# Scheduling hints: pinned order for the weight-sum instructions, and per-tile reuse waits for the merge, output-projection and second-norm pools

A Trainium2 kernel in Tile, reviewed for correctness before it was run.

## The reference

~~~python
import jax
import jax.numpy as jnp
from jax import lax
import numpy as np
D_MODEL = 1024
BATCH = 1
SEQ = 1024
DEPTH = 1
N_META = 16
CHUNK = 128
PAD = CHUNK - N_META
RET_HEADS = 4
RET_QK_DIM = 128
RET_V_DIM = 256
RET_QK = RET_HEADS * RET_QK_DIM
RET_V = RET_HEADS * RET_V_DIM
SSD_D_INNER = 2 * D_MODEL
SSD_HEAD_DIM = 64
SSD_HEADS = SSD_D_INNER // SSD_HEAD_DIM
SSD_GROUPS = 4
SSD_HPG = SSD_HEADS // SSD_GROUPS
SSD_STATE = 128
SSD_CONV = 3
SSD_XBC = SSD_D_INNER + 2 * SSD_GROUPS * SSD_STATE
D_FF = 2816
FFN_CONV = 3
EPS = 1e-6
ROPE_BASE = 10000.0
IN_SIZES = (RET_QK, RET_QK, RET_V, RET_V, SSD_D_INNER, SSD_XBC, SSD_HEADS, SSD_HEADS, D_MODEL, D_MODEL)
D_IN = sum(IN_SIZES)
kernel_name = 'hybrid_retnet_ssd_encoder_block'
def _split(t, sizes):
    out = []
    start = 0
    for s in sizes:
        out.append(t[..., start:start + s])
        start += s
    return out
def rms_norm(x, w):
    x32 = x.astype(jnp.float32)
    y = x32 * lax.rsqrt(jnp.mean(x32 * x32, axis=-1, keepdims=True) + EPS)
    return y.astype(x.dtype) * w
def group_rms_norm(x, w, groups):
    shp = x.shape
    xg = x.reshape(shp[:-1] + (groups, shp[-1] // groups)).astype(jnp.float32)
    y = xg * lax.rsqrt(jnp.mean(xg * xg, axis=-1, keepdims=True) + EPS)
    return y.reshape(shp).astype(x.dtype) * w
def head_group_norm(y):
    y32 = y.astype(jnp.float32)
    mu = jnp.mean(y32, axis=-1, keepdims=True)
    var = jnp.mean(jnp.square(y32 - mu), axis=-1, keepdims=True)
    return ((y32 - mu) * lax.rsqrt(var + EPS)).astype(y.dtype)
def dw_conv_centred(x, w, b):
    k = w.shape[0]
    y = lax.conv_general_dilated(x, w[:, None, :], window_strides=(1,), padding=[(k // 2, k // 2)],
                                 dimension_numbers=('NWC', 'WIO', 'NWC'), feature_group_count=x.shape[-1])
    return y + b
def rotary(x, pos):
    half = x.shape[-1] // 2
    inv = ROPE_BASE ** (-jnp.arange(half, dtype=jnp.float32) / half)
    ang = pos.astype(jnp.float32)[:, None] * inv[None, :]
    cos = jnp.cos(ang)[None, :, None, :].astype(x.dtype)
    sin = jnp.sin(ang)[None, :, None, :].astype(x.dtype)
    x1, x2 = x[..., :half], x[..., half:]
    return jnp.concatenate([x1 * cos - x2 * sin, x1 * sin + x2 * cos], axis=-1)
def pad_front(t):
    return jnp.pad(t, ((0, 0), (PAD, 0)) + ((0, 0),) * (t.ndim - 2))
def to_chunks(t):
    return t.reshape((t.shape[0], t.shape[1] // CHUNK, CHUNK) + t.shape[2:])
def from_chunks(t):
    return t.reshape((t.shape[0], t.shape[1] * CHUNK) + t.shape[3:])
def flip_seq(t):
    return jnp.flip(t, axis=1)
def exclusive_chunk_scan(states, decays):
    s = jnp.moveaxis(states, 1, 0)
    d = jnp.moveaxis(decays, 1, 0)
    def step(carry, sd):
        s_n, d_n = sd
        return carry * d_n + s_n, carry
    _, prev = lax.scan(step, jnp.zeros_like(s[0]), (s, d))
    return jnp.moveaxis(prev, 0, 1)
def retention_intra(qc, kc, vc, log_gamma):
    pos = jnp.arange(CHUNK, dtype=jnp.float32)
    dist = jnp.abs(pos[:, None] - pos[None, :])
    dmat = jnp.exp(log_gamma[:, None, None] * dist[None]).astype(qc.dtype)
    s = jnp.einsum('bnlhd,bnshd->bnhls', qc, kc) * dmat
    return jnp.einsum('bnhls,bnshe->bnlhe', s, vc)
def retention_cross_forward(qc, kc, vc, log_gamma):
    pos = jnp.arange(CHUNK, dtype=jnp.float32)
    k_dec = jnp.exp((CHUNK - 1 - pos)[:, None] * log_gamma[None, :]).astype(kc.dtype)
    q_dec = jnp.exp((pos + 1)[:, None] * log_gamma[None, :]).astype(qc.dtype)
    states = jnp.einsum('bnshd,sh,bnshe->bnhde', kc, k_dec, vc)
    b, n = states.shape[:2]
    chunk_dec = jnp.broadcast_to(jnp.exp(CHUNK * log_gamma).astype(states.dtype)[None, None, :, None, None],
                                 (b, n, RET_HEADS, 1, 1))
    prev = exclusive_chunk_scan(states, chunk_dec)
    return jnp.einsum('bnlhd,lh,bnhde->bnlhe', qc, q_dec, prev)
def bidirectional_retention(q, k, v, log_gamma):
    qc, kc, vc = to_chunks(q), to_chunks(k), to_chunks(v)
    y = retention_intra(qc, kc, vc, log_gamma) + retention_cross_forward(qc, kc, vc, log_gamma)
    qr, kr, vr = to_chunks(flip_seq(q)), to_chunks(flip_seq(k)), to_chunks(flip_seq(v))
    y_back = flip_seq(from_chunks(retention_cross_forward(qr, kr, vr, log_gamma)))
    return from_chunks(y) + y_back
def ssd_scan_forward(x, dt, a, bm, cm):
    b, lp = x.shape[:2]
    n = lp // CHUNK
    xd = (x * dt[..., None]).reshape(b, n, CHUNK, SSD_GROUPS, SSD_HPG, SSD_HEAD_DIM)
    acs = jnp.cumsum((dt * a).astype(jnp.float32).reshape(b, n, CHUNK, SSD_GROUPS, SSD_HPG), axis=2)
    bc = to_chunks(bm)
    cc = to_chunks(cm)
    diff = acs[:, :, :, None] - acs[:, :, None, :]
    tri = jnp.tril(jnp.ones((CHUNK, CHUNK), dtype=bool))[:, :, None, None]
    lmat = jnp.exp(jnp.where(tri, diff, -jnp.inf)).astype(x.dtype)
    cb = jnp.einsum('bclgn,bcsgn->bclsg', cc, bc)
    y_intra = jnp.einsum('bclsgh,bcsghp->bclghp', cb[..., None] * lmat, xd)
    decay_end = jnp.exp(acs[:, :, -1:] - acs).astype(x.dtype)
    states = jnp.einsum('bcsgn,bcsgh,bcsghp->bcghpn', bc, decay_end, xd)
    chunk_dec = jnp.exp(acs[:, :, -1]).astype(x.dtype)[..., None, None]
    prev = exclusive_chunk_scan(states, chunk_dec)
    y_off = jnp.einsum('bclgn,bclgh,bcghpn->bclghp', cc, jnp.exp(acs).astype(x.dtype), prev)
    return (y_intra + y_off).reshape(b, lp, SSD_HEADS, SSD_HEAD_DIM)
def hybrid_layer(h, pos, norm_mix_w, w_in, ret_gn_w, w_ret_out, w_ssd_conv, b_ssd_conv,
                 dt_bias_f, dt_bias_b, a_log_f, a_log_b, d_skip, ssd_norm_w, w_ssd_out, w_out,
                 norm_ffn_w, w_ffn_up, w_ffn_conv, b_ffn_conv, w_ffn_down):
    b, l, _ = h.shape
    u = rms_norm(h, norm_mix_w)
    proj = u @ w_in
    q, k, v, g_ret, z, xbc, dt_f, dt_b, gate_ret, gate_ssd = _split(proj, IN_SIZES)
    log_gamma = jnp.log(1.0 - 2.0 ** (-5.0 - jnp.arange(RET_HEADS, dtype=jnp.float32)))
    q = rotary(q.reshape(b, l, RET_HEADS, RET_QK_DIM), pos)
    k = rotary(k.reshape(b, l, RET_HEADS, RET_QK_DIM), pos) * (RET_QK_DIM ** -0.5)
    v = v.reshape(b, l, RET_HEADS, RET_V_DIM)
    y_ret = bidirectional_retention(pad_front(q), pad_front(k), pad_front(v), log_gamma)[:, PAD:]
    y_ret = head_group_norm(y_ret).reshape(b, l, RET_V) * ret_gn_w
    y_ret = (jax.nn.silu(g_ret) * y_ret) @ w_ret_out
    xbc = jax.nn.silu(dw_conv_centred(xbc, w_ssd_conv, b_ssd_conv))
    xs, bm, cm = _split(xbc, (SSD_D_INNER, SSD_GROUPS * SSD_STATE, SSD_GROUPS * SSD_STATE))
    xs = xs.reshape(b, l, SSD_HEADS, SSD_HEAD_DIM)
    bm = bm.reshape(b, l, SSD_GROUPS, SSD_STATE)
    cm = cm.reshape(b, l, SSD_GROUPS, SSD_STATE)
    dtf = jax.nn.softplus(dt_f + dt_bias_f)
    dtb = jax.nn.softplus(dt_b + dt_bias_b)
    a_f = -jnp.exp(a_log_f.astype(jnp.float32))
    a_b = -jnp.exp(a_log_b.astype(jnp.float32))
    xp, bp, cp = pad_front(xs), pad_front(bm), pad_front(cm)
    y_f = ssd_scan_forward(xp, pad_front(dtf), a_f, bp, cp)
    y_b = flip_seq(ssd_scan_forward(flip_seq(xp), flip_seq(pad_front(dtb)), a_b, flip_seq(bp), flip_seq(cp)))
    y = (y_f + y_b)[:, PAD:] + xs * d_skip[:, None]
    y = y.reshape(b, l, SSD_D_INNER) * jax.nn.silu(z)
    y_ssd = group_rms_norm(y, ssd_norm_w, SSD_GROUPS) @ w_ssd_out
    merged = jax.nn.sigmoid(gate_ret) * y_ret + jax.nn.sigmoid(gate_ssd) * y_ssd
    h = h + merged @ w_out
    f = dw_conv_centred(rms_norm(h, norm_ffn_w) @ w_ffn_up, w_ffn_conv, b_ffn_conv)
    fg, fu = _split(f, (D_FF, D_FF))
    return h + (jax.nn.silu(fg) * fu) @ w_ffn_down
def setup_inputs(seed: int = 0) -> dict:
    key = jax.random.key(seed)
    ks = jax.random.split(key, 24)
    f32 = jnp.float32
    def nrm(k, shape, scale):
        return jax.random.normal(k, shape, f32) * scale
    dt0 = jnp.exp(jax.random.uniform(ks[8], (2, DEPTH, SSD_HEADS), f32, minval=np.log(1e-3), maxval=np.log(1e-1)))
    dt_bias = dt0 + jnp.log(-jnp.expm1(-dt0))
    a_log = jnp.log(jax.random.uniform(ks[9], (2, DEPTH, SSD_HEADS), f32, minval=1.0, maxval=16.0))
    return {
        'x': nrm(ks[0], (BATCH, SEQ, D_MODEL), 1.0),
        'meta_tokens': nrm(ks[1], (N_META, D_MODEL), 1.0),
        'norm_mix_w': 1.0 + nrm(ks[2], (DEPTH, D_MODEL), 0.02),
        'w_in': nrm(ks[3], (DEPTH, D_MODEL, D_IN), D_MODEL ** -0.5),
        'ret_gn_w': 1.0 + nrm(ks[4], (DEPTH, RET_V), 0.02),
        'w_ret_out': nrm(ks[5], (DEPTH, RET_V, D_MODEL), RET_V ** -0.5),
        'w_ssd_conv': nrm(ks[6], (DEPTH, SSD_CONV, SSD_XBC), SSD_CONV ** -0.5),
        'b_ssd_conv': nrm(ks[7], (DEPTH, SSD_XBC), 0.02),
        'dt_bias_f': dt_bias[0],
        'dt_bias_b': dt_bias[1],
        'a_log_f': a_log[0],
        'a_log_b': a_log[1],
        'd_skip': 1.0 + nrm(ks[10], (DEPTH, SSD_HEADS), 0.02),
        'ssd_norm_w': 1.0 + nrm(ks[11], (DEPTH, SSD_D_INNER), 0.02),
        'w_ssd_out': nrm(ks[12], (DEPTH, SSD_D_INNER, D_MODEL), SSD_D_INNER ** -0.5),
        'w_out': nrm(ks[13], (DEPTH, D_MODEL, D_MODEL), D_MODEL ** -0.5),
        'norm_ffn_w': 1.0 + nrm(ks[14], (DEPTH, D_MODEL), 0.02),
        'w_ffn_up': nrm(ks[15], (DEPTH, D_MODEL, 2 * D_FF), D_MODEL ** -0.5),
        'w_ffn_conv': nrm(ks[16], (DEPTH, FFN_CONV, 2 * D_FF), FFN_CONV ** -0.5),
        'b_ffn_conv': nrm(ks[17], (DEPTH, 2 * D_FF), 0.02),
        'w_ffn_down': nrm(ks[18], (DEPTH, D_FF, D_MODEL), D_FF ** -0.5),
        'final_norm_w': 1.0 + nrm(ks[19], (D_MODEL,), 0.02),
    }
def reference(x, meta_tokens, norm_mix_w, w_in, ret_gn_w, w_ret_out, w_ssd_conv, b_ssd_conv,
              dt_bias_f, dt_bias_b, a_log_f, a_log_b, d_skip, ssd_norm_w, w_ssd_out, w_out,
              norm_ffn_w, w_ffn_up, w_ffn_conv, b_ffn_conv, w_ffn_down, final_norm_w):
    b = x.shape[0]
    meta = jnp.broadcast_to(meta_tokens[None].astype(x.dtype), (b, N_META, D_MODEL))
    h = jnp.concatenate([meta, x], axis=1)
    pos = jnp.arange(h.shape[1])
    for i in range(DEPTH):
        h = hybrid_layer(h, pos, norm_mix_w[i], w_in[i], ret_gn_w[i], w_ret_out[i], w_ssd_conv[i], b_ssd_conv[i],
                         dt_bias_f[i], dt_bias_b[i], a_log_f[i], a_log_b[i], d_skip[i], ssd_norm_w[i], w_ssd_out[i],
                         w_out[i], norm_ffn_w[i], w_ffn_up[i], w_ffn_conv[i], b_ffn_conv[i], w_ffn_down[i])
    h = rms_norm(h, final_norm_w)
    return h[:, N_META:]
_first_inputs = setup_inputs
def setup_inputs(seed=0):
    import zlib
    import numpy as np
    out = dict(_first_inputs(seed))
    spreads = {}
    factors = {'norm_mix_w': 2.805,
     'ret_gn_w': 8.0,
     'b_ssd_conv': 3.437,
     'd_skip': 8.0,
     'ssd_norm_w': 5.653,
     'norm_ffn_w': 4.355,
     'b_ffn_conv': 4.444,
     'final_norm_w': 2.837}
    for name, (base, spread) in spreads.items():
        noise = np.random.default_rng([zlib.crc32(name.encode()), seed]).standard_normal(out[name].shape)
        drawn = base * np.exp(spread * noise) if base else spread * noise
        out[name] = jnp.asarray(drawn.astype(out[name].dtype))
    for name, factor in factors.items():
        out[name] = (out[name] * factor).astype(out[name].dtype)
    return out
_narrow_inputs = setup_inputs
def setup_inputs(seed=0):
    out = dict(_narrow_inputs(seed))
    wider = {'b_ssd_conv': 4.85, 'd_skip': 12.0, 'ssd_norm_w': 7.22, 'final_norm_w': 3.2}
    for name, times in wider.items():
        mean = out[name].mean()
        out[name] = (mean + times * (out[name] - mean)).astype(out[name].dtype)
    return out
_drawn_inputs = setup_inputs
def setup_inputs(seed=0):
    import zlib
    import numpy as np
    out = dict(_drawn_inputs(seed))
    spreads = {}
    factors = {'d_skip': 5.492}
    for name, (base, spread) in spreads.items():
        noise = np.random.default_rng([zlib.crc32(name.encode()), seed]).standard_normal(out[name].shape)
        drawn = base * np.exp(spread * noise) if base else spread * noise
        out[name] = jnp.asarray(drawn.astype(out[name].dtype))
    for name, factor in factors.items():
        out[name] = (out[name] * factor).astype(out[name].dtype)
    return out
~~~

## The kernel before

This version passed the check below.

Parts that the change does not touch are left out, as marked.

~~~python
from contextlib import ExitStack
import numpy as np
import concourse.bass as bass
import concourse.tile as tile
from concourse import mybir
F32 = mybir.dt.float32
F32R = mybir.dt.float32r
U32 = mybir.dt.uint32
AF = mybir.ActivationFunctionType
ALU = mybir.AluOpType
PSUM = bass.MemoryType.PSUM
DRAM = bass.MemoryType.DRAM
P = 128
D = 1024
SEQ = 1024
NMETA = 16
L = SEQ + NMETA
CH = 128
NC = 1 + SEQ // CH
KT = D // P
HR = 4
G = 4
HG = 8
HD = 64
DFF = 2816
NF = DFF // P
EPS = 1e-6
T0 = NMETA - 2
NB = L - T0
BLK_A = [(0, 348), (348, 346), (694, 346)]
BLK_U = [(0, 144), (144, 256), (400, 304), (704, 336)]
BLK_B = [(0, 342), (342, 342), (684, 342)]
RND = [((0, 256), 256), ((512, 770), 258)]
RB = [((0, 256), (256, 256)), ((512, 258), (770, 256))]
PARTS = [(0, 4), (4, 4), (8, 4), (12, 4), (16, 3), (19, 3)]
_VEC = {}
# ... lines 37 to 41 left out
NVEC = _n
_CST = {}
# ... lines 44 to 47 left out
NCST = _n
# ... lines 49 to 74 left out
def hybrid_kernel(ctx, tc, t):
    nc = tc.nc
    wp = ctx.enter_context(tc.tile_pool(name="wp", bufs=2))
    cp = ctx.enter_context(tc.tile_pool(name="cp", bufs=1))
    ev = ctx.enter_context(tc.tile_pool(name="ev", bufs=2))
    dr = ctx.enter_context(tc.tile_pool(name="dr", bufs=1, space=DRAM))
    pd = ctx.enter_context(tc.tile_pool(name="pd", bufs=3, space=PSUM))
    pm = ctx.enter_context(tc.tile_pool(name="pm", bufs=5, space=PSUM))
    vec = cp.tile([P, NVEC], F32, name="vec")
    cst = cp.tile([P, NCST], F32, name="cst")
# ... lines 85 to 92 left out
    eps = cp.tile([P, 1], F32, name="eps")
    nc.gpsimd.memset(eps, EPS)
    warm = cp.tile([P, 1], F32, name="warm")
    mhalf = cp.tile([P, 1], F32, name="mhalf")
    nc.gpsimd.memset(mhalf, -0.5)
    nc.scalar.activation(warm, eps, AF.Sqrt)
    vdt = cp.tile([P, 2], F32, name="vdt")
    def wload(src, n=1024):
        raw = wp.tile([P, 1024], F32, name="wraw", tag="wraw", bufs=2)
        nc.sync.dma_start(out=raw[:, :n], in_=src)
        hi = wp.tile([P, 1024], F32R, name="whi", tag="whi", bufs=3)
        lo = wp.tile([P, 1024], F32R, name="wlo", tag="wlo", bufs=3)
# ... lines 105 to 113 left out
    def fm(hi, lo, bh, bl, nk, t0, n, m=P, off=0):
        ps = pd.tile([P, 512], F32, name="psd", tag="psd")
# ... lines 116 to 118 left out
    def split(pool, src, n, name, bufs):
        hi = pool.tile([P, n], F32R, name=name + "h", tag=name + "h", bufs=bufs)
        lo = pool.tile([P, n], F32R, name=name + "l", tag=name + "l", bufs=bufs)
# ... lines 122 to 125 left out
    up = phA.enter_context(tc.tile_pool(name="up", bufs=1, side="right"))
    uh = up.tile([P, KT, L], F32R, name="uh")
    ul = up.tile([P, KT, L], F32R, name="ul")
# ... lines 129 to 131 left out
    cv = cv_es.enter_context(tc.tile_pool(name="cv", bufs=1, side="right"))
    um = cv.tile([P, KT, 48], F32R, name="um")
    z_d = [[dr.tile([cst_len(c), 512], F32, name=f"z_{g}_{c}", tag=f"z_{g}_{c}") for c in range(NC)] for g in range(G)]
    yb_d = [[dr.tile([cst_len(c), 512], F32, name=f"yb_{g}_{c}", tag=f"yb_{g}_{c}") for c in range(NC - 1)] for g in range(G)]
    row_d = [[dr.tile([2, HG, cst_len(c)], F32, name=f"row_{g}_{c}", tag=f"row_{g}_{c}") for c in range(NC)] for g in range(G)]
    dec_d = dr.tile([P, 5], F32, name="dec_d", tag="dec_d")
    ys_d = [dr.tile([P, 4, NB], F32, name=f"ys_{g}", tag=f"ys_{g}") for g in range(G)]
    yr_d = [dr.tile([P, 2, NB], F32, name=f"yr_{h}", tag=f"yr_{h}") for h in range(HR)]
    gate_d = [dr.tile([P, NB], F32, name=f"gate_{i}", tag=f"gate_{i}") for i in range(16)]
    h2_d = dr.tile([P, KT, NB], F32, name="h2_d", tag="h2_d")
    act_d = [dr.tile([P, SEQ], F32, name=f"act_{j}", tag=f"act_{j}") for j in range(NF)]
    ws_d = [dr.tile([P, 2, 1024], F32, name=f"ws_{j}", tag=f"ws_{j}") for j in range(NF)]
    xp_es = ExitStack()
    xp = xp_es.enter_context(tc.tile_pool(name="xp", bufs=1, side="right"))
    UN = max(n for _, n in BLK_U)
    xt = [xp.tile([P, KT, n], F32, name=f"xt{b}", tag=f"xt{b}") for b, (_, n) in enumerate(BLK_U)]
# ... lines 148 to 151 left out
    def u_sum(b):
        t0, n = BLK_U[b]
        ps = pm.tile([P, 512], F32, name="psn", tag="psm")
        for i in range(2):
            sq = xp.tile([P, 4, n], F32, name="sq", tag="sq", bufs=2)
# ... lines 157 to 160 left out
        rs = xp.tile([P, UN], F32, name="rs", tag="rs", bufs=2)
# ... lines 162 to 164 left out
    def u_block(b):
        t0, n = BLK_U[b]
        rs = urs[b]
        for i in range(2):
            uf = xp.tile([P, 4, n], F32, name="uf", tag="uf", bufs=2)
# ... lines 170 to 180 left out
    def tm(w, c, ps=None):
        s, n = cst_start(c), cst_len(c)
        if ps is None:
            ps = pd.tile([P, 512], F32, name="psd", tag="psd")
        if c == 0:
# ... lines 186 to 189 left out
            lo = ev.tile([P, 348], F32, name="tlo", tag="ev", bufs=2)
# ... lines 191 to 198 left out
    def z_steps(g):
        steps = []
        w = zw[g]
        def one(j, c):
            def f():
# ... lines 204 to 210 left out
                if c % 2:
                    w["ps"] = pd.tile([P, 512], F32, name="psd", tag="psd")
                ps = w["ps"]
                tm(w[j], c, ps[:, (1 - c % 2) * 256:])
                if c % 2 == 0:
                    tag = "cacc" if c % 4 else "craw"
                    zs = cv.tile([P, L if c % 4 else L + 2], F32, name="zs", tag=tag, bufs=1)
# ... lines 218 to 225 left out
    def gate_steps(i0, i1):
        steps = []
        w = {}
        def one(i, b):
            def f():
# ... lines 231 to 234 left out
                gs = ev.tile([P, 348], F32, name="gs", tag="ev", bufs=2)
# ... lines 236 to 246 left out
    ra = ret_es.enter_context(tc.tile_pool(name="ra", bufs=1))
    cos = ra.tile([P, L], F32, name="cos")
    sin = ra.tile([P, L], F32, name="sin")
    rb = []
    def ret_dense(h, st):
        steps = []
        vorder = [1, 0] + list(range(2, NC)) if h == 0 else list(range(NC - 1, -1, -1))
        def alloc():
            st["k"] = ra.tile([P, L], F32, name="rk", tag="rk", bufs=2)
            st["v0"] = ra.tile([16, 256], F32, name="rv0", tag="rv0", bufs=2)
            st["v"] = ra.tile([P, 8, 256], F32, name="rv", tag="rv", bufs=2)
        steps.append((0.0, alloc))
        def qk(name, f, b):
            def go():
                if b == 0:
                    if name == "q":
                        st["q"] = rb[0].tile([P, L], F32, name="rq", tag="rq", bufs=2)
# ... lines 264 to 268 left out
                sw = ra.tile([P, 348], F32, name="sw", tag="sw", bufs=2)
# ... lines 270 to 290 left out
        def gg(i, b):
            def go():
                if b == 0:
                    if i == 0:
                        st["g"] = rb[0].tile([P, 2, NB], F32, name="rg", tag="rg", bufs=2)
# ... lines 296 to 305 left out
    def ret_steps(h, st):
# ... lines 307 to 314 left out
        def kt(c):
            n = cst_len(c)
            pk = pm.tile([P, 512], F32, name="psk", tag="psm")
            nc.tensor.transpose(pk[:n, :P], tk("k", c), ident)
            for d in range(2):
                if (d == 0 and c == NC - 1) or (d == 1 and c == 0):
                    continue
                kd = rb[0].tile([P, P], F32, name=f"kd{d}", tag=f"kd{d}", bufs=2 if d else 8)
                nc.scalar.activation(kd[:n], pk[:n, :P], AF.Copy, scale=C("kdec" if c else "kdec0", 2 * h + d, 1)[:n])
                st[("kd", d, c)] = kd
        def state(c, d, prev, tag):
            n = cst_len(c)
            ps = pm.tile([P, 512], F32, name="pss", tag="psm")
            nc.tensor.matmul(ps[:, :256], st[("kd", d, c)][:n], vv(c), start=True, stop=True)
            new = rb[0].tile([P, 256], F32, name=tag, tag=tag, bufs=8 if d else 2)
            if prev is None:
                nc.vector.tensor_copy(new, ps[:, :256])
            else:
                nc.vector.scalar_tensor_tensor(new, prev, gch, ps[:, :256], op0=ALU.mult, op1=ALU.add)
            return new
        def back(c):
            st[("pb", c - 1)] = state(c, 1, st.get(("pb", c)), "rpb")
        def qdl():
            st["qdc"] = rb[0].tile([P, 2, CH], F32, name="qdc", tag="qdc", bufs=1)
            nc.sync.dma_start(out=st["qdc"], in_=t["qdec"][h].partition_broadcast(P).rearrange("p (d l) -> p d l", d=2))
        def fa(c):
            n = cst_len(c)
            ps = pm.tile([P, 512], F32, name="psq", tag="psm")
            nc.tensor.matmul(ps[:n, :n], tk("k", c), tk("q", c), start=True, stop=True)
            sm = rb[0].tile([P, P], F32, name="rs", tag="rs", bufs=2)
            nc.vector.tensor_tensor(sm[:n, :n], ps[:n, :n], rb[1][:n, h * CH:h * CH + n], op=ALU.mult)
            st[("sm", c)] = sm
            for d in range(2):
                if (d == 1 and c == NC - 1) or (d == 0 and c == 0):
                    continue
                qd = rb[0].tile([P, P], F32, name=f"qd{d}", tag=f"qd{d}", bufs=2)
                nc.gpsimd.tensor_tensor(qd[:, :n], tk("q", c), st["qdc"][:, d, CH - n:CH], op=ALU.mult)
                st[("qd", d, c)] = qd
        def fb(c):
            n = cst_len(c)
            py = pm.tile([P, 512], F32, name="psy", tag="psm")
            mms = []
            if c < NC - 1:
                mms.append((st[("qd", 1, c)][:, :n], st[("pb", c)]))
            mms.append((st[("sm", c)][:n, :n], vv(c)))
            if c > 0:
                mms.append((st[("qd", 0, c)][:, :n], st["pf"]))
            for i, (a, b) in enumerate(mms):
                nc.tensor.matmul(py[:n, :256], a, b, start=(i == 0), stop=(i == len(mms) - 1))
            if c < NC - 1:
                st["pf"] = state(c, 0, st.get("pf") if c > 0 else None, "rpf")
            bs = rb[0].tile([P, 10], F32, name="bs", tag="bs", bufs=2)
            nc.vector.bn_stats(bs[:n, 0:6], py[:n, :256])
            nc.vector.bn_aggr(bs[:n, 6:8], bs[:n, 0:6])
            nc.gpsimd.tensor_scalar(bs[:n, 7:8], bs[:n, 7:8], EPS, None, op0=ALU.add)
            nc.gpsimd.tensor_tensor(bs[:n, 8:9], bs[:n, 7:8], mhalf[:n], op=ALU.pow)
            y = rb[0].tile([P, 256], F32, name="ry", tag="ry", bufs=2)
            nc.vector.tensor_scalar(y[:n], py[:n, :256], bs[:n, 6:7], bs[:n, 8:9], op0=ALU.subtract, op1=ALU.mult)
            st[("y", c)] = y
        def fc(c):
            n = cst_len(c)
            y = st[("y", c)]
            pt = pm.tile([P, 512], F32, name="ptr", tag="psm")
            for i in range(2):
                nc.tensor.transpose(pt[:, i * 128:i * 128 + n], y[:n, i * 128:(i + 1) * 128], ident[:n, :n])
            lo = T0 if c == 0 else 0
            m = n - lo
            s = cst_start(c) + lo - T0
            yt = rb[0].tile([P, 2, CH], F32, name="ryt", tag="ryt", bufs=2)
            for i in range(2):
                nc.vector.scalar_tensor_tensor(yt[:, i, :m], pt[:, i * 128 + lo:i * 128 + n], V("ret_gn", 2 * h + i),
                                               st["g"][:, i, s:s + m], op0=ALU.mult, op1=ALU.mult)
            nc.sync.dma_start(out=yr_d[h][:, :, s:s + m], in_=yt[:, :, :m])
        def add(cost, fn, *a):
            steps.append((cost, lambda: fn(*a)))
        add(0.1, qdl)
        add(0.7, kt, NC - 1)
        for c in range(NC - 1, 0, -1):
            add(0.7, kt, c - 1)
            add(0.7, back, c)
        add(1, fa, 0)
        for c in range(NC):
            if c + 1 < NC:
                add(1, fa, c + 1)
            add(2, fb, c)
            if c:
                add(1, fc, c - 1)
        add(1, fc, NC - 1)
        return steps
    def sum_steps(us):
        steps = []
        def part(src, s_):
            return src.rearrange("p (h s c) -> p s h c", h=2, s=2)[:, s_]
        def load(u):
            j, s_ = u // 2, u % 2
            a, b = [rb[0].tile([P, 2, 256], F32, name=f"ws{i}", tag=f"ws{i}", bufs=2) for i in range(2)]
            nc.sync.dma_start(out=a, in_=part(t["w_up"][j], s_))
            nc.sync.dma_start(out=b, in_=part(t["w_up"][NF + j], s_))
            wsum[u] = a, b
        def add(u):
            a, b = wsum[u]
            a11, a12, a21, a22 = a[:, 0, :], a[:, 1, :], b[:, 0, :], b[:, 1, :]
            nc.gpsimd.tensor_tensor(a22, a21, a22, op=ALU.add)
            nc.gpsimd.tensor_sub(a21, a11, a21)
            nc.gpsimd.tensor_sub(a11, a22, a11)
            nc.gpsimd.tensor_sub(a12, a12, a11)
        def store(u):
            for i, x in enumerate(wsum.pop(u)):
                nc.sync.dma_start(out=part(ws_d[u // 2][:, i, :], u % 2), in_=x)
        for u in us:
            if u == 0:
                steps += [(0.0, lambda: load(0)), (0.0, lambda: load(1))]
            steps += [(0.0, lambda u=u: add(u)), (0.0, lambda u=u: store(u))]
            if u + 2 < 2 * NF:
                steps.append((0.0, lambda u=u: load(u + 2)))
        return steps
    wsum = {}
    def spread(a, b):
        out = []
        k = 0
        for i, x in enumerate(a):
            out.append(x)
            while k < len(b) and (k + 1) * len(a) <= (i + 1) * len(b):
                out.append(b[k])
                k += 1
        return out + b[k:]
    str_ = [dict() for _ in range(HR)]
    st = str_[0]
    u_load(0)
    nc.sync.dma_start(out=cst, in_=t["cst"])
    nc.sync.dma_start(out=vec, in_=t["vec"])
    st["wv"] = [wload(t["w_v"][0])]
    u_load(1)
    st["wv"].append(wload(t["w_v"][1]))
    u_load(2)
    st["wk"] = wload(t["w_qk"][4])
    u_load(3)
    nc.sync.dma_start(out=cos, in_=t["cos"])
    nc.sync.dma_start(out=sin, in_=t["sin"])
    nc.sync.dma_start(out=vdt, in_=t["vdt"])
    dense = ret_dense(0, st)
    run(dense[:1])
    kd_, vd_, rest = dense[1:4], dense[4:13], dense[13:]
    u_sum(0)
    u_block(0)
    u_sum(1)
    run(vd_[:2])
    u_block(1)
    u_sum(2)
    run(vd_[2:4] + kd_[:1])
    u_block(2)
    u_sum(3)
    run(vd_[4:6] + kd_[1:2])
    u_block(3)
    run(vd_[6:] + kd_[2:])
    xp_es.close()
    rp = ret_es.enter_context(tc.tile_pool(name="rp", bufs=1))
    rb.append(rp)
    rdec = rp.tile([P, HR * CH], F32, name="rdec")
    nc.sync.dma_start(out=rdec, in_=t["rdec"])
    rb.append(rdec)
    run(rest)
    left = []
    for h in range(HR):
        steps = ret_steps(h, str_[h])
        dense = ret_dense(h + 1, str_[h + 1]) if h + 1 < HR else z_steps(0)[:-3]
        dense = spread(dense, sum_steps(range(12 * h, min(12 * h + 12, 2 * NF))))
        merge(steps[:-2], dense, left, 3)
        left = steps[-2:]
    merge([], z_steps(0)[-3:], left, 2)
    ret_es.close()
    tp = ExitStack()
    tpp = tp.enter_context(tc.tile_pool(name="tp", bufs=1))
    tok = tpp.tile([P, NC, 4, 64], F32, name="tok")
    dec = tpp.tile([P, 5 * P], F32, name="dec")
    ssd_es = ExitStack()
    sp = ssd_es.enter_context(tc.tile_pool(name="sp", bufs=1))
    dskip = sp.tile([P, 32], F32, name="dskip")
    nc.sync.dma_start(out=dskip, in_=t["dskip"].partition_broadcast(P))
    umask = sp.tile([P, P], F32, name="umask")
    nc.sync.dma_start(out=umask, in_=t["umask"])
    XC = [0, 1, 1, 1, 1, 2, 2, 2, 2]
    XI = [0, 0, 1, 2, 3, 0, 1, 2, 3]
    HW = NMETA + 4 * CH
    HB = [(0, 0, 264), (0, 264, 264), (1, 0, 256), (1, 256, 256)]
    hw = (HW, L - HW)
    def half(c):
        return (0, 0, c) if c == 0 else (0, NMETA + (c - 1) * CH, c) if c < 5 else (1, (c - 5) * CH, c - 5)
    def dt_steps():
        tags = ["xw", "pb", "zz", "yl", "y", "pf"] * 2
        def T(name):
            tag = tags.pop()
            return sp.tile([P, HW], F32, name="dt_" + name, tag=tag, bufs=3 if tag == "pb" else 2)
        st = {}
        def mm(i):
# ... lines 510 to 518 left out
        def chain():
            xx = st["xx"]
            nc.vector.tensor_scalar(xx, xx, vdt[:, 0:1], None, op0=ALU.add)
            av = sp.tile([P, 1], F32, name="av")
# ... lines 523 to 556 left out
            ce = sp.tile([P, 5], F32, name="ce")
# ... lines 558 to 577 left out
            dece = sp.tile([P, 5], F32, name="dece")
# ... lines 579 to 594 left out
        def tok_step(c):
            def f():
# ... lines 597 to 599 left out
                ps = pm.tile([P, 512], F32, name="pst", tag="psm")
# ... lines 601 to 606 left out
    def xbc_steps(g, st):
        steps = []
        def alloc():
            st["bt"] = sp.tile([P, L], F32, name="bt", tag="bt")
            st["ct"] = sp.tile([P, L], F32, name="ct", tag="ct")
            st["x"] = [sp.tile([16, 1, 640], F32, name="x0", tag="x0"),
                       sp.tile([P, 4, 640], F32, name="x1", tag="x1"),
                       sp.tile([P, 4, 640], F32, name="x2", tag="x2")]
        steps.append((0.0, alloc))
        def one(f, kind, i, b):
            def go():
                if b == 0:
                    st["w"] = wload(t["w_xbc"][f])
                    st["raw"] = cv.tile([P, L + 2], F32, name="craw", tag="craw", bufs=1)
# ... lines 621 to 626 left out
                if b == 2:
                    acc = cv.tile([P, L], F32, name="cacc", tag="cacc", bufs=1)
# ... lines 629 to 636 left out
        def tr(kind, i):
            def go():
                dst = st[("dst", kind, i)]
                col = 512 if kind == "B" else i * 128
                for grp, cs_ in ((2, (5, 6, 7, 8)), (1, (1, 2, 3, 4)), (0, (0,))):
                    pt = pm.tile([P, 512], F32, name="ptx", tag="psm")
# ... lines 643 to 664 left out
    def ssd_steps(g, st):
# ... lines 666 to 673 left out
        def weigh(c, d):
            n = cst_len(c)
            xw = sp.tile([P, 512], F32, name="xw", tag="xw", bufs=2)
            nc.gpsimd.tensor_tensor(hv(xw[:n]), hv(xc(c)), bc(tq(c, 1, g, d), n), op=ALU.mult)
            st[("xw", d, c)] = xw
        def state(c, d, prev, tag):
            n = cst_len(c)
            ps = pm.tile([P, 512], F32, name="pss", tag="psm")
            nc.tensor.matmul(ps, bk(c), st[("xw", d, c)][:n], start=True, stop=True)
            new = sp.tile([P, 512], F32, name=tag, tag=tag, bufs=3 if d else 2)
# ... lines 684 to 696 left out
        def bd(c):
            n = cst_len(c - 1)
            ps = pm.tile([P, 512], F32, name="psb", tag="psm")
            nc.tensor.matmul(ps[:n, :], tk("ct", c - 1), st[("pb", c)], start=True, stop=True)
            yb = sp.tile([P, 512], F32, name="yb", tag="yb", bufs=1)
            nc.vector.tensor_tensor(hv(yb[:n]), hv(ps[:n]), bc(tq(c - 1, 2, g, 1), n), op=ALU.mult)
            nc.sync.dma_start(out=yb_d[g][c - 1], in_=yb[:n])
        def load(c):
            n = cst_len(c)
            br = sp.tile([P, 16, CH], F32, name="br", tag="br", bufs=2)
# ... lines 707 to 709 left out
        def load2(c):
            n = cst_len(c)
            zz = sp.tile([P, 512], F32, name="zz", tag="zz", bufs=2)
            nc.sync.dma_start(out=zz[:n], in_=z_d[g][c])
            yl = None
            if c < NC - 1:
                yl = sp.tile([P, 512], F32, name="yl", tag="yl", bufs=2)
                nc.sync.dma_start(out=yl[:n], in_=yb_d[g][c])
            st[("l2", c)] = zz, yl
        def fa(c):
# ... lines 720 to 726 left out
            pc = pm.tile([P, 512], F32, name="psc", tag="psm")
            nc.tensor.matmul(pc[:n, :n], tk("bt", c), tk("ct", c), start=True, stop=True)
            cb = pc[:n, :n]
            dg = sp.tile([P, P], F32, name="dg", tag="dg", bufs=1)
            cd = sp.tile([P, 9], F32, name="cd", tag="cd", bufs=2)
# ... lines 732 to 738 left out
        def fb(c):
            n = cst_len(c)
            br = st[("br", c)]
            zz, yl = st[("l2", c)]
            cd = st[("cd", c)]
            x = xc(c)
            t1 = sp.tile([P, 512], F32, name="t1", tag="t1", bufs=1)
            nc.gpsimd.tensor_tensor(hv(t1[:n]), hv(x), bc(cd[:n, 0:8], n), op=ALU.mult)
            if yl is not None:
                nc.gpsimd.tensor_tensor(t1[:n], t1[:n], yl[:n], op=ALU.add)
            y = sp.tile([P, 512], F32, name="y", tag="y", bufs=2)
            st[("y", c)] = y
            pi = pm.tile([P, 512], F32, name="psi", tag="psm")
            for h in range(HG):
                nc.tensor.matmul(pi[:n, h * HD:(h + 1) * HD], br[:n, h, :n], x[:, h * HD:(h + 1) * HD],
                                 start=True, stop=True)
            if c > 0:
                pf = pm.tile([P, 512], F32, name="psf", tag="psm")
                nc.tensor.matmul(pf[:n], tk("ct", c), st["pf"], start=True, stop=True)
                nc.vector.tensor_tensor(hv(y[:n]), hv(pf[:n]), bc(tq(c, 2, g, 0), n), op=ALU.mult)
                nc.gpsimd.tensor_tensor(t1[:n], t1[:n], y[:n], op=ALU.add)
            nc.vector.tensor_tensor(y[:n], pi[:n], t1[:n], op=ALU.add)
            if c < NC - 1:
                st["pf"] = state(c, 0, st.get("pf") if c > 0 else None, "pf")
            nc.vector.tensor_tensor(y[:n], y[:n], zz[:n], op=ALU.mult)
            sm = sp.tile([P, 2], F32, name="sm", tag="sm", bufs=2)
            nc.scalar.activation(t1[:n], y[:n], AF.Square, accum_out=sm[:n, 0:1])
            nc.gpsimd.tensor_scalar(sm[:n, 0:1], sm[:n, 0:1], 1.0 / 512, EPS, op0=ALU.mult, op1=ALU.add)
            nc.gpsimd.tensor_tensor(sm[:n, 1:2], sm[:n, 0:1], mhalf[:n], op=ALU.pow)
            nc.scalar.activation(y[:n], y[:n], AF.Copy, scale=sm[:n, 1:2])
        def fc(c):
            n = cst_len(c)
            y = st[("y", c)]
            pt = pm.tile([P, 512], F32, name="pty", tag="psm")
            for i in range(4):
                nc.tensor.transpose(pt[:, i * 128:i * 128 + n], y[:n, i * 128:(i + 1) * 128], ident[:n, :n])
            yt = sp.tile([P, 4, CH], F32, name="yt", tag="yt", bufs=2)
            lo = T0 if c == 0 else 0
            m = n - lo
            for i in range(4):
                nc.scalar.activation(yt[:, i, :m], pt[:, i * 128 + lo:i * 128 + n], AF.Copy, scale=V("ssd_norm", 4 * g + i))
            s = cst_start(c) + lo - T0
            nc.sync.dma_start(out=ys_d[g][:, :, s:s + m], in_=yt[:, :, :m])
        def add(steps, cost, fn, *a):
            steps.append((cost, lambda: fn(*a)))
        add(steps_b, 0.5, ba, NC - 1)
        for c in range(NC - 1, 0, -1):
            if c > 1:
                add(steps_b, 0.5, ba, c - 1)
            add(steps_b, 1.5, bb, c)
            if c < NC - 1:
                add(steps_b, 1.0, bd, c + 1)
        add(steps_b, 1.0, bd, 1)
        add(steps_f, 0.0, load, 0)
        add(steps_f, 0.0, load, 1)
        add(steps_f, 4, fa, 0)
        add(steps_f, 0.0, load2, 0)
        for c in range(NC):
            if c + 1 < NC:
                add(steps_f, 4, fa, c + 1)
                add(steps_f, 0.0, load2, c + 1)
            if c > 1:
                add(steps_f, 1.5, fc, c - 2)
            add(steps_f, 5, fb, c)
            if c + 2 < NC:
                add(steps_f, 0.0, load, c + 2)
        add(steps_f, 1.5, fc, NC - 2)
        add(steps_f, 1.5, fc, NC - 1)
        return steps_b, steps_f
    stg = [dict() for _ in range(G)]
    dm, dc, dk = dt_steps()
    left = []
    for g in range(G):
        xs = xbc_steps(g, stg[g])
        if g == 0:
            run(dm + dc)
            merge(dk, xs, npre=12)
        else:
            merge([], xs, left, 3)
        sb, sf = ssd_steps(g, stg[g])
        steps = sb + sf
        steps, left = steps[:-1], steps[-1:]
        merge(steps, z_steps(g + 1) + gate_steps(2 * g, 2 * g + 2) if g + 1 < G else gate_steps(6, 14), npre=1)
    last_gates = gate_steps(14, 16)
    run(last_gates[:1])
    run(left)
    cv_es.close()
    ssd_es.close()
    tp.close()
    sg = ctx.enter_context(tc.tile_pool(name="sg", bufs=2))
    hp = ctx.enter_context(tc.tile_pool(name="hp", bufs=1))
    hb = hp.tile([P, KT, NB + 2], F32, name="hb")
    nc.gpsimd.memset(hb[:, :, NB:NB + 2], 0.0)
    h2 = [hb[:, d, :] for d in range(KT)]
    phL = ExitStack()
    lp = phL.enter_context(tc.tile_pool(name="lp", bufs=1))
    HN = NB // 2
    def kblock(pool, name, src):
        hs, ls = [], []
        for k in range(KT):
            h_ = pool.tile([P, NB], F32R, name=name + "h", tag=name + "h", bufs=KT)
            l_ = pool.tile([P, NB], F32R, name=name + "l", tag=name + "l", bufs=KT)
            for i in range(2):
                a = sg.tile([P, HN], F32, name="ka", tag="ka", bufs=3)
                sl = slice(i * HN, (i + 1) * HN)
                nc.sync.dma_start(out=a, in_=src(k)[:, sl])
                nc.scalar.copy(h_[:, sl], a)
                nc.vector.tensor_sub(l_[:, sl], a, h_[:, sl].bitcast(F32))
            hs.append(h_)
            ls.append(l_)
        return hs, ls
    def gated(w, ops, gate, b):
        t0, n = BLK_B[b]
        gt = sg.tile([P, 342], F32, name="gt", tag="gt", bufs=2)
        nc.sync.dma_start(out=gt, in_=gate_d[gate][:, t0:t0 + n])
        ps = fm(w[0], w[1], ops[0], ops[1], KT, t0, n)
        nc.vector.scalar_tensor_tensor(gt, gt, 1.0, ps[:, :n], op0=ALU.add, op1=ALU.mult)
        return gt
    rops = kblock(lp, "kr", lambda k: yr_d[k // 2][:, k % 2, :])
    run(last_gates[1:])
    phA.close()
    phR = ExitStack()
    bp = phR.enter_context(tc.tile_pool(name="bp", bufs=1, side="right"))
    for d in range(KT):
        w = wload(t["w_ro"][d])
        for b, (t0, n) in enumerate(BLK_B):
            gt = gated(w, rops, d, b)
            nc.gpsimd.tensor_copy(h2[d][:, t0:t0 + n], gt)
        if d == 0:
            sops = kblock(bp, "ks", lambda k: ys_d[k // 4][:, k % 4, :])
    for d in range(KT):
        w = wload(t["w_so"][2 * d])
        for b, (t0, n) in enumerate(BLK_B):
            gt = gated(w, sops, 8 + d, b)
            m = h2[d][:, t0:t0 + n]
            nc.gpsimd.tensor_tensor(m, m, gt, op=ALU.add)
        if d == 0:
            sops1 = kblock(lp, "kr", lambda k: ys_d[2 + k // 4][:, k % 4, :])
    phR.close()
    phM = ExitStack()
    mp = phM.enter_context(tc.tile_pool(name="mp", bufs=1, side="right"))
    mh, ml = [], []
    for d in range(KT):
        w = wload(t["w_so"][2 * d + 1])
        a = mp.tile([P, NB], F32R, name=f"mh{d}", tag=f"mh{d}")
        e = mp.tile([P, NB], F32R, name=f"ml{d}", tag=f"ml{d}")
        for b, (t0, n) in enumerate(BLK_B):
            gt = gated(w, sops1, 8 + d, b)
            m = h2[d][:, t0:t0 + n]
            nc.gpsimd.tensor_tensor(m, m, gt, op=ALU.add)
            nc.scalar.activation(a[:, t0:t0 + n], m, AF.Copy, scale=0.5)
            nc.vector.scalar_tensor_tensor(e[:, t0:t0 + n], m, 0.5, a[:, t0:t0 + n].bitcast(F32), op0=ALU.mult, op1=ALU.subtract)
        mh.append(a)
        ml.append(e)
    phL.close()
    oa_es = ExitStack()
    oa = oa_es.enter_context(tc.tile_pool(name="oa", bufs=1))
    OPS = ("b11", "t2", "t1", "t3", "b21", "t4", "b22")
    def op_tiles(pool, r):
        n = RND[r][1]
        return {o: [pool.tile([P, 4, n], F32R, name=f"{o}{x}{r}", tag=f"{o}{x}") for x in "hl"] for o in OPS}
    ops = [op_tiles(oa, 0), None]
    wo_es = ExitStack()
    wo = wo_es.enter_context(tc.tile_pool(name="wo", bufs=2, side="right"))
    def row_rms(x, n):
        k = (n + P - 1) // P
        w = n // k
        ps = pm.tile([P, 512], F32, name="psn", tag="psm")
        q = sg.tile([P, 342], F32, name="rms", tag="gt", bufs=2)
        for i in range(k):
            nc.tensor.matmul(ps[:w, i:i + 1], x[:, i * w:(i + 1) * w], ones[:, 0:1], start=True, stop=True)
        r = q[:w, n:n + k]
        nc.scalar.activation(r, ps[:w, :k], AF.Sqrt, bias=eps[:w], scale=1.0 / D)
        nc.vector.reciprocal(r, r)
        ps = pm.tile([P, 512], F32, name="psn", tag="psm")
        for i in range(k):
            c = slice(i * w, (i + 1) * w)
            nc.scalar.activation(q[:w, c], ident[:w, :w], AF.Copy, scale=r[:, i:i + 1])
            nc.tensor.matmul(ps[:, c], ones[:w], q[:w, c], start=True, stop=True)
        nc.scalar.copy(x, ps[:, :n])
    def norm2_steps(r, acc):
        t0 = RB[r][0][0]
        m = RB[r][0][1] + RB[r][1][1]
        n = RND[r][1]
        u = [[hb[:, 4 * k:4 * k + 4, s:s + n] for s in RND[r][0]] for k in range(2)]
        t1, t3, t2, t4 = u[0][0], u[0][1], u[1][1], u[1][0]
        def put(o, src):
            hi, lo = ops[r][o]
            nc.scalar.copy(hi, src)
            nc.vector.tensor_sub(lo, src, hi.bitcast(F32))
        def scale(q):
            b0, bn = RB[r][q]
            x = acc[:, b0 - t0:b0 - t0 + bn]
            row_rms(x, bn)
        def norm(d0, q):
            b0, bn = RB[r][q]
            for d in range(d0, d0 + 4):
                hs = hb[:, d, b0:b0 + bn]
                nc.vector.scalar_tensor_tensor(hs, hs, V("norm_ffn", d), acc[:, b0 - t0:b0 - t0 + bn], op0=ALU.mult, op1=ALU.mult)
        steps = [lambda: scale(0), lambda: norm(0, 0), lambda: scale(1), lambda: norm(0, 1),
                 lambda: put("b11", u[0][0]), lambda: nc.vector.tensor_sub(t1, u[0][1], u[0][0]),
                 lambda: norm(4, 0), lambda: put("b21", u[1][0]), lambda: norm(4, 1), lambda: put("t1", t1),
                 lambda: put("b22", u[1][1]), lambda: nc.vector.tensor_sub(t3, u[1][1], u[0][1]),
                 lambda: nc.vector.tensor_sub(t2, u[1][1], t1), lambda: put("t2", t2),
                 lambda: nc.vector.tensor_sub(t4, u[1][0], t2), lambda: put("t3", t3), lambda: put("t4", t4)]
        return steps
    pend = None
    for r in range(2):
        t0 = RB[r][0][0]
        m = RB[r][0][1] + RB[r][1][1]
        acc = sg.tile([P, 516], F32, name="acc", tag="ka", bufs=3)
        for d in range(KT):
            hi, lo = wload(t["w_o"][d])
            xr = wo.tile([P, 516], F32, name="xr", tag="xr")
            nc.sync.dma_start(out=xr[:, :m], in_=t["xT"][:, d, T0 + t0:T0 + t0 + m])
            hs = hb[:, d, t0:t0 + m]
            for b0, bn in RB[r]:
                ps = fm(hi, lo, mh, ml, KT, b0, bn)
                sl = slice(b0 - t0, b0 - t0 + bn)
                nc.vector.tensor_tensor(hs[:, sl], ps[:, :bn], xr[:, sl], op=ALU.add)
            nc.sync.dma_start(out=h2_d[:, d, t0:t0 + m], in_=hs)
            if d == 0:
                nc.scalar.activation(acc[:, :m], hs, AF.Square)
            else:
                sq = wo.tile([P, 516], F32, name="sq2", tag="sq")
                nc.scalar.activation(sq[:, :m], hs, AF.Square)
                nc.gpsimd.tensor_tensor(acc[:, :m], acc[:, :m], sq[:, :m], op=ALU.add)
            if d and pend is not None:
                run([(0, x) for x in pend[:3]])
                pend = pend[3:]
        pend = norm2_steps(r, acc)
    wo_es.close()
    phM.close()
    ob_es = ExitStack()
    ob = ob_es.enter_context(tc.tile_pool(name="ob", bufs=1, side="right", reuse_waits="tile"))
    wx = ob_es.enter_context(tc.tile_pool(name="wx", bufs=2, side="right", reuse_waits="tile"))
    ops[1] = op_tiles(ob, 1)
    halves = [[], []]
    for i in range(5):
        pool, nb = (wp, 3) if i < 3 else (wx, 2)
        for x, hl in zip(("whi", "wlo"), halves):
            tl = pool.tile([P, 1024], F32R, name=x, tag=x, bufs=nb)
            hl += [tl[:, :512], tl[:, 512:]]
    raws = []
    for i in range(2):
        tl = wp.tile([P, 1024], F32, name="wraw", tag="wraw", bufs=2)
        raws += [tl[:, :512], tl[:, 512:]]
    raws += [hb[:, q, c:c + 512] for c in (0, 512) for q in (2, 7)]
    def wsrc(j, o):
        a, b = t["w_up"][j], t["w_up"][NF + j]
        s2, s3 = ws_d[j][:, 0, :], ws_d[j][:, 1, :]
        return {"b11": a[:, :512], "t2": s2[:, :512], "t1": s3[:, 512:], "t3": s3[:, :512], "b21": a[:, 512:],
                "t4": b[:, 512:], "b22": s2[:, 512:]}[o]
    ORDER = ("b11", "t2", "t1", "t3", "b21", "t4", "b22")
    PASS = [(0, (0,)), (1, (0, 1)), (0, (1,))] + [(j, (0, 1)) for j in range(2, NF)]
    UNITS = [(i, o) for i in range(len(PASS)) for o in ORDER]
# ... lines 995 to 1027 left out
    def up_round(w, f, r):
# ... lines 1029 to 1033 left out
        def bank(pool, tag):
            return pool.tile([P, 512], F32, name="psu", tag=tag)
# ... lines 1036 to 1062 left out
    def conv_steps(j, f):
        o = [hb[:, q, 0:SEQ] for q in (3, 4)]
        def mid(half):
# ... lines 1066 to 1068 left out
            nc.scalar.activation(o[half], raw[:, 2:2 + SEQ], AF.Identity, bias=V("fconv_b", fi), scale=V("fconv_w", 3 * fi + 1))
        def side(half, tap):
            fi = half * NF + j
            nc.vector.scalar_tensor_tensor(o[half], f[half][:, 1 + tap:1 + tap + SEQ], V("fconv_w", 3 * fi + tap), o[half],
                                           op0=ALU.mult, op1=ALU.add)
        def fin():
# ... lines 1075 to 1077 left out
            nc.sync.dma_start(out=act_d[j], in_=o[0])
        return [lambda: mid(0), lambda: (side(0, 0), mid(1)), lambda: side(0, 2),
                lambda: (nc.scalar.activation(o[0], o[0], AF.Silu), side(1, 0)), lambda: side(1, 2), fin, lambda: None]
    conv = {}
    for _ in range(6):
# ... lines 1083 to 1113 left out
    ROW = (2, 7, 5, 6, 0, 1, 3, 4)
    ob_es.close()
    oa_es.close()
    fp_es = ExitStack()
    fp = fp_es.enter_context(tc.tile_pool(name="fp", bufs=1, side="right", reuse_waits="tile"))
    hrow = [hb[:, ROW[d], 0:SEQ] for d in range(KT)]
    acth, actl = {}, {}
    def act_load(j):
        a = fp.tile([P, 2, SEQ], F32R, name="ahl", tag="ahl", bufs=11)
        raw = act_raw.pop(j, None)
        if raw is None:
            raw = fp.tile([P, SEQ], F32, name="ar", tag="ar", bufs=4)
# ... lines 1126 to 1129 left out
    def down_mm(w, p0, t0, n):
        ps = pm.tile([P, 512], F32, name="psw", tag="psm")
# ... lines 1132 to 1151 left out
    def last_down():
# ... lines 1153 to 1165 left out
        for t0, n in ((0, 256), (256, 256), (512, 256), (768, 256)):
            last = t0 + n == SEQ
            acc = sg.tile([P, 512], F32, name="acc3", tag="ka", bufs=3)
            for d in range(KT):
# ... lines 1170 to 1174 left out
                else:
                    sq = fp.tile([P, 512], F32, name="sq3", tag="sq", bufs=2)
# ... lines 1177 to 1263 left out
def _build(tc, args):
    with ExitStack() as ctx:
        hybrid_kernel(ctx, tc, args)
def kernel(**inputs):
    import concourse.bacc as _bacc
# ... lines 1269 to 1271 left out
    args = {n: nc.dram_tensor("in_" + n, a.shape, mybir.dt.from_np(a.dtype), kind="ExternalInput").ap() for n, a in arrays.items()}
    args["out"] = nc.dram_tensor("out_0", (D, SEQ), F32, kind="ExternalOutput").ap()
# ... lines 1274 to 1279 left out
~~~

## The change

The change leaves the arithmetic alone and steers the Tile scheduler. The first Pool add of each weight-sum unit and the two stores of its result are wrapped in `tc.keep_in_program_order`, which is meant to keep them from drifting among the retention work. Seven SBUF pools opened after the SSD phase get `reuse_waits="tile"`. Their tiles then wait only for the earlier tiles whose bytes they take over, so merge loads and operand splits can start sooner.

~~~diff
--- before.py
+++ after.py
@@ -413,15 +413,15 @@
             wsum[u] = a, b
         def add(u):
             a, b = wsum[u]
             a11, a12, a21, a22 = a[:, 0, :], a[:, 1, :], b[:, 0, :], b[:, 1, :]
-            nc.gpsimd.tensor_tensor(a22, a21, a22, op=ALU.add)
+            tc.keep_in_program_order(nc.gpsimd.tensor_tensor(a22, a21, a22, op=ALU.add))
             nc.gpsimd.tensor_sub(a21, a11, a21)
             nc.gpsimd.tensor_sub(a11, a22, a11)
             nc.gpsimd.tensor_sub(a12, a12, a11)
         def store(u):
             for i, x in enumerate(wsum.pop(u)):
-                nc.sync.dma_start(out=part(ws_d[u // 2][:, i, :], u % 2), in_=x)
+                tc.keep_in_program_order(nc.sync.dma_start(out=part(ws_d[u // 2][:, i, :], u % 2), in_=x))
         for u in us:
             if u == 0:
                 steps += [(0.0, lambda: load(0)), (0.0, lambda: load(1))]
             steps += [(0.0, lambda u=u: add(u)), (0.0, lambda u=u: store(u))]
@@ -824,15 +824,15 @@
     run(left)
     cv_es.close()
     ssd_es.close()
     tp.close()
-    sg = ctx.enter_context(tc.tile_pool(name="sg", bufs=2))
-    hp = ctx.enter_context(tc.tile_pool(name="hp", bufs=1))
+    sg = ctx.enter_context(tc.tile_pool(name="sg", bufs=2, reuse_waits="tile"))
+    hp = ctx.enter_context(tc.tile_pool(name="hp", bufs=1, reuse_waits="tile"))
     hb = hp.tile([P, KT, NB + 2], F32, name="hb")
     nc.gpsimd.memset(hb[:, :, NB:NB + 2], 0.0)
     h2 = [hb[:, d, :] for d in range(KT)]
     phL = ExitStack()
-    lp = phL.enter_context(tc.tile_pool(name="lp", bufs=1))
+    lp = phL.enter_context(tc.tile_pool(name="lp", bufs=1, reuse_waits="tile"))
     HN = NB // 2
     def kblock(pool, name, src):
         hs, ls = [], []
         for k in range(KT):
@@ -857,9 +857,9 @@
     rops = kblock(lp, "kr", lambda k: yr_d[k // 2][:, k % 2, :])
     run(last_gates[1:])
     phA.close()
     phR = ExitStack()
-    bp = phR.enter_context(tc.tile_pool(name="bp", bufs=1, side="right"))
+    bp = phR.enter_context(tc.tile_pool(name="bp", bufs=1, side="right", reuse_waits="tile"))
     for d in range(KT):
         w = wload(t["w_ro"][d])
         for b, (t0, n) in enumerate(BLK_B):
             gt = gated(w, rops, d, b)
@@ -875,9 +875,9 @@
         if d == 0:
             sops1 = kblock(lp, "kr", lambda k: ys_d[2 + k // 4][:, k % 4, :])
     phR.close()
     phM = ExitStack()
-    mp = phM.enter_context(tc.tile_pool(name="mp", bufs=1, side="right"))
+    mp = phM.enter_context(tc.tile_pool(name="mp", bufs=1, side="right", reuse_waits="tile"))
     mh, ml = [], []
     for d in range(KT):
         w = wload(t["w_so"][2 * d + 1])
         a = mp.tile([P, NB], F32R, name=f"mh{d}", tag=f"mh{d}")
@@ -891,16 +891,16 @@
         mh.append(a)
         ml.append(e)
     phL.close()
     oa_es = ExitStack()
-    oa = oa_es.enter_context(tc.tile_pool(name="oa", bufs=1))
+    oa = oa_es.enter_context(tc.tile_pool(name="oa", bufs=1, reuse_waits="tile"))
     OPS = ("b11", "t2", "t1", "t3", "b21", "t4", "b22")
     def op_tiles(pool, r):
         n = RND[r][1]
         return {o: [pool.tile([P, 4, n], F32R, name=f"{o}{x}{r}", tag=f"{o}{x}") for x in "hl"] for o in OPS}
     ops = [op_tiles(oa, 0), None]
     wo_es = ExitStack()
-    wo = wo_es.enter_context(tc.tile_pool(name="wo", bufs=2, side="right"))
+    wo = wo_es.enter_context(tc.tile_pool(name="wo", bufs=2, side="right", reuse_waits="tile"))
     def row_rms(x, n):
         k = (n + P - 1) // P
         w = n // k
         ps = pm.tile([P, 512], F32, name="psn", tag="psm")
~~~

## The check

The check is the build for the chip, then a run in the instruction-level simulator with its race detector on. The run must end, and the outputs must be finite and agree with the reference within bounds. The ways it can end:

A. it passes
B. a data race: two accesses to the same memory (SBUF, PSUM or DRAM) that nothing orders, a PSUM bank conflict among them
C. a semaphore race: a wait that different increments can meet, or an increment or clear that is not ordered with a wait and can change what the wait sees
D. deadlock or hang: instructions wait on each other for ever, whether the build finds the cycle, the simulator stops, or the run times out
E. NaN or inf turns up in an output or on the way
F. wrong values: finite, but they differ from the reference by more than the check allows
G. a read of memory that was never written or still holds another tile's data, or an access out of bounds
H. the build refuses the kernel: no space, an operand or instruction that the hardware rules do not allow, or a check of the builder such as low-precision accumulation
I. the chip stops the program with an error

## The review, before the run

No operand, shape, tag, `bufs` count or call order changes. What can break is ordering, slot progress, or builder acceptance.

**Pinned weight sums.** The traced order is load 0, load 1, add 0, store 0, load 2, add 1, store 1, load 3, and so on. Tags `ws0` and `ws1` have `bufs=2`, and `load(u + 2)` is traced after `store(u)`, so traced order never needs a third slot. Ranges are 0–11, 12–23, 24–35 and 36–43. `wsum` carries two loaded units across heads, and the last two units load nothing. All 44 units are popped before `ret_es.close()`.

Only the first Pool instruction of `add` is pinned. The second overwrites `a21`, which the first reads. The third reads `a22`, which the first wrote, and overwrites `a11`, which the second reads. The fourth reads the new `a11`. Data dependencies fix the chain, and each store reads tiles that the chain wrote.

**Can pinning deadlock?** It could if a pinned instruction had to follow one whose slot is freed only later in the trace. Neighbouring tags in traced order:
- `kd1` (2): `back(c)` follows `kt(c-1)`, so two are live.
- `kd0` (8) and `rpb` (8): eight per head, consumed by `fb` before the next head.
- `qdc` (1): the last `fa` precedes the next `qdl`.
- `rg` (2): the previous head's last two `fc` steps are merged early, before the later gate work writes a third.
- `wraw` (2): `wload` traces its load and conversions together.

The earliest unissued instruction can therefore always go.

**Per-tile reuse.** The kernel before already used this option for `ob`, `wx` and `fp`, so the builder accepts it. The danger would be a wait attached only to a tile's first write while another engine writes other bytes, if Tile places it so. Going tile by tile:
- `hb` is first written by `nc.gpsimd.memset(hb[:, :, NB:NB + 2], 0.0)`. The next writers are `nc.gpsimd.tensor_copy(h2[d]...)`, also Pool. Vector writes come much later, through `mh` and `ml`.
- `kr` and `ks` high tiles are written by Scalar in both halves, low tiles by Vector in both.
- `mh{d}` is Scalar only and `ml{d}` Vector only.
- `oa` high and low parts are one full write each.
- `ka`, `gt` and `xr` begin with a DMA. `acc`, `sq2` and `rms` begin on Scalar, and `acc` is then accumulated in dependency order.

**Overlaps.** `sg` needs 3·2064 + 2·1368 = 8928 bytes, inside the 9216 of `tok`. `hb` covers the rest of `tok`, `dec` and some `sp` tiles. `bp` and `mp` each need 16·4104 = 65664 bytes, over `up` at 66560. `wo` sits above `mp` and touches the end of `up` and tiles of `cv`, two generations back. This stacking deserves the least trust, since it needs the tracker to remember tiles older than the last pool. `wx` already reached slightly past `wo` in the passing version. The `up` and `cv` tiles feed gates and SSD data consumed well before the `w_o` loop.

**Slots on early starts.** `ka` (3), `gt` (2) and `kr` (8) are first written in traced order. An early `ka` load waits for a `ka` slot, which the copy and subtraction into `kr` or `ks` free. `sops1` reuses `kr` after every `rops` matmul is traced. `oa` takes over `kr` memory after the last `sops1` use.

**Other.** DRAM stores to `ws_d`, `yr_d` and `gate_d` remain tracked tiles. SBUF footprint, PSUM use (3 + 5 banks) and numerics are unchanged. Second-norm reads reach column 770 + 258 = 1028 = NB + 2, which the memset covers. `keep_in_program_order` is not seen elsewhere in the shown code, so a small builder risk remains.

Chances: A 81%, B 4%, C 1%, D 6%, E 1%, F 1%, G 2%, H 4%, I 0%.

Forecast: A

## The result

The version passed the check. It also gave the right result on a Trainium2 chip.

## Which parts matter

Each of these was run through the same check:

- the change without its part at lines 828 to 834 (from `sg = ctx.enter_context(tc.tile_pool(name="sg", bufs=2))`) of the kernel before: passed the check
- the change without its part at lines 861 to 861 (from `bp = phR.enter_context(tc.tile_pool(name="bp", bufs=1, side="right"))`) of the kernel before: passed the check
- the change without its part at lines 895 to 902 (from `oa = oa_es.enter_context(tc.tile_pool(name="oa", bufs=1))`) of the kernel before: passed the check

## Why

The arithmetic is untouched, so the pass rests on ordering, slot progress and builder acceptance.

**Pinned weight sums.** The traced order per unit is `add(u)`, `store(u)`, then `load(u + 2)`. Tags `ws0` and `ws1` have `bufs=2`, and loads 0 and 1 come first, so two units are live and the third is loaded only after the store that frees its slot. A pinned store therefore never stands behind a load that needs that store. Had `load(u + 2)` been traced before the pinned `store(u)`, the load would have needed a third slot, with its release held behind it: a likely build deadlock (not run).

Only the first Pool add is pinned, yet the chain stays right. `a21` is read by the first instruction and overwritten by the second. `a11` is read by the second and overwritten by the third. `a22` goes from the first to the third, and the new `a11` goes to the fourth. Tile tracks these dependencies. The four ranges cover units 0 to 43, and every entry of `wsum` is popped before `ret_es.close()`.

**`hb` in `hp`.** Its first write is `nc.gpsimd.memset(hb[:, :, NB:NB + 2], 0.0)`, which touches only the last two columns. The next writes are `nc.gpsimd.tensor_copy(h2[d][:, t0:t0 + n], gt)`, on the same engine. If the reuse wait sat only on the first write, a different engine writing the other columns would be the slip to fear (not run). The same memset supplies the last two columns that the second norm reads: the last slice starts at 770 and is 258 long, which ends at 1028 = `NB + 2`.

**`kr` and `ka` in `lp` and `sg`.** `sops1` takes the slots of `rops`, eight each of `krh` and `krl`. It is traced inside the second `d` loop, after every `rops` matmul. A `ka` load may run early, but its slot is freed by the copy and subtraction into `kr` or `ks`, and what those wait for, the matmuls on the old `kr` tiles among it, is traced earlier. No cycle is seen.

**Memory taken over across generations.** `mp` needs 65664 bytes per partition where `up` had 66560. By these sizes `wo` (8256 bytes) starts in the last 896 bytes of `up` and runs 7360 bytes into `cv`, which `bp` and `mp` never covered. So `wo` must wait for tiles older than the pool just closed. In the kernel before, `wx`, already with the per-tile option, ended at 57792 + 16384 = 74176. Without padding that is past the end of `wo` at 73920 and inside `cv`, and the pass of that version would suggest that the tracker remembers such tiles. If each tile is rounded up to 32 bytes per partition, `wo` ends at 74368, beyond `wx`, and `wx` in the earlier pass says nothing on this point. The stronger evidence is that the full version passed with the race detector on.

**What the runs decide.** The whole change passed. So did the change without its `sg`/`hp`/`lp` part, without its `bp` part, and without its `oa`/`wo` part. None of those three is needed for the others to pass. The pinning and the `mp` line were not left out in any of these three runs. The build also accepted `keep_in_program_order`, which the printed code uses nowhere else.

**Not settled.** The exact meaning of `reuse_waits="tile"` and `keep_in_program_order` is not defined in anything shown. `merge` is among the lines left out, so the interleaving of steps is inferred. The byte offsets assume plain stacking of pools without padding; with tiles rounded up to 32 bytes `wo` still reaches into both `up` and `cv`, by 512 and 7808 bytes. Whether the change saves time is not run.

## On a chip

The version also gave the right result on a Trainium2 chip, so correctness is closed for that run. Whether every later run meets the same timing, and whether the new order is faster, stays open; nothing shown settles either.

## The review in hindsight

The forecast was right. Two steps led to it. One was the slot count, "traced order never needs a third slot", which follows from `load(u + 2)` standing after `store(u)`. The other was the walk through first writers, which saw that `hb` begins with a partial memset on Pool and that Pool also makes the next writes; it matters only if the reuse wait sits on the first write alone. The remark that `wx` already reached slightly past `wo` was aimed at the place it trusted least, but it holds only if tiles are not padded; with tiles rounded up to 32 bytes `wx` ends below the end of `wo`.

One real gap remains: "The earliest unissued instruction can therefore always go" was concluded from five neighbouring tag groups. `rk`, `rv`, `rq`, `psm` and `psd` were not listed, although pinned instructions share the trace with them. `rk`, `rv` and `rq` do hold: with `bufs=2`, the two `fc` steps carried over from the previous head use none of that head's `rk`, `rv` or `rq` (they read its `y` and `g`), so head h and head h + 1 fill the two slots.

## What to carry to other kernels

When instructions are pinned to traced order, list every tag of limited `bufs` around them and check that each slot is released by code traced before the write that needs it. Then compute which older tiles' bytes the pool takes over, including pools closed more than one generation ago. An earlier passing use of the same option over the same kind of overlap is some evidence, not proof, and the overlap has to be computed with padding counted.
